# Transformer trunk: four feed-forward blocks, an attention mixer, a matrix-memory mixer

A Trainium2 kernel in raw Bass, and a series of changes to it. Each change is traced through the code, then its result is given.

The kernel runs four feed-forward blocks around an even (attention and convolution) and an odd (memory and pooling) mixer, on five engine queues ordered only by counting semaphores. Weight chunks pass through a ring of four `raw` slots; the scalar engine makes the high half `wh`, the gpsimd engine the low half `wl`, and the tensor engine runs three passes per product into PSUM accumulator slots. In each up step the vector engine scales `gate` and `up`, the scalar engine applies Silu, the vector engine multiplies, and the result is split into `hh` and `hl`, 22 tiles each. Setup and mixer tensors, the bias `table` among them, are laid over the later tiles of `hh` and `hl`, so waits must keep their lifetimes apart. `table` goes out to `table_dram` before the first block writes over it and comes back later as skewed bias views.

## The inputs

The reference program's inputs, by name, type and shape:

~~~text
x: float32 [1, 512, 1024]
meta_tokens: float32 [16, 1024]
rel_bias: float32 [32, 8]
norm_gains: float32 [2, 3, 1024]
final_norm: float32 [1024]
ffn_w_gate: float32 [2, 2, 1024, 2816]
ffn_w_up: float32 [2, 2, 1024, 2816]
ffn_w_down: float32 [2, 2, 2816, 1024]
ev_w_in: float32 [1, 1024, 2304]
ev_conv_w: float32 [1, 3, 512]
ev_sinks: float32 [1, 8]
ev_w_out: float32 [1, 1024, 1024]
od_w_in: float32 [1, 1024, 2568]
od_b_gates: float32 [1, 8]
od_pool_w: float32 [1, 4, 128, 128]
od_pool_scale: float32 [1, 512]
od_w_out: float32 [1, 1024, 1024]
~~~

## The kernel

This version passes the check below. Parts that the changes do not touch are left out, as marked.

~~~python
import concourse.bass as bass
from concourse import mybir
from contextlib import ExitStack
F32 = mybir.dt.float32
F32R = mybir.dt.float32r
ALU = mybir.AluOpType
ACT = mybir.ActivationFunctionType
AX = mybir.AxisListType
P = 128
D_MODEL = 1024
D_FF = 2816
N_META = 16
SEQ = 512
L = N_META + SEQ
EPS = 1e-6
NEG = -1e30
KT = D_MODEL // P
FT = D_FF // P
HALF = L // 2
RING = 4
CW = 8 * P
DOWN_PARTS = ((0, 8), (8, 15), (15, 22))
CHUNKS_UP, CHUNKS_DOWN = 2 * FT, 3 * KT
CHUNKS_FFN = CHUNKS_UP + CHUNKS_DOWN
TILES_FFN = 2 * FT + KT
EV_TILES = 18
OD_TILES = 21
CHUNK, TILE = {}, {}
# ... lines 29 to 34 left out
CHUNKS, TILES = _n, _t
def acc_slot(tile):
    for name, count in (("ev_in", EV_TILES), ("od_in", OD_TILES)):
        if TILE[name] <= tile < TILE[name] + count and tile - TILE[name] >= 4:
            return (tile - TILE[name]) % 2
    name = max((n for n in TILE if TILE[n] <= tile), key=lambda n: TILE[n])
    return (tile - TILE[name]) % 4
def tiles_before(tile):
    return max([u + 1 for u in range(tile) if acc_slot(u) == acc_slot(tile)], default=0)
HD = 64
TABLE = 320
REL0 = 191
KEYS = 208
GROUPS = [(None, 0)] + [(b, hh) for b in range(4) for hh in range(2)]
MH = 4
MC = 4
M_SCALE = float(P) ** -0.5
POOL_WINDOWS = (2, 4, 8, 16)
A_SLOT, A2_SLOT, B_SLOT, C_SLOT = (4, 8, 11, 14), (6, 9, 12, 15), (7, 10, 13, 16), (8, 11, 14, 17)
POOL_BANK = (4, 7, 4, 7)
def head_place(hh_i, e):
    return 2 * (hh_i + e // 4) + e % 2, e // 2 % 2
def head_slot_keys(b):
    if b is None:
        return N_META, 0, 0
    if b == 0:
        return N_META, P, N_META
    return N_META, 3 * HD, N_META + HD * (2 * b - 1)
def trunk(nc, x_dram, gains, w_gu, w_dn, ev_in, ev_out, od_in, od_out, conv_w, sinks, rel_bias, gate_b, pool_w,
          pool_scale, ident_in, onehot_in, causal_in, sel_in, out):
    table_dram = nc.dram_tensor("bias_table", [P, 8, TABLE], F32, kind="Internal").ap()
    with ExitStack() as ctx:
        def sb(name, shape, dt=F32):
            return ctx.enter_context(nc.sbuf_tensor(name, shape, dt))
        def sem(name):
            return ctx.enter_context(nc.semaphore(name))
# ... lines 71 to 91 left out
        hidden_at = (nc.sbuf_base + 31) // 32 * 32
        sb("hidden_region", [P, 2 * FT * L + 8])
        hh = nc.alloc_sbuf_tensor_at("hh", [P, FT, L], F32R, offset=hidden_at)
        hl = nc.alloc_sbuf_tensor_at("hl", [P, FT, L], F32R, offset=hidden_at + FT * row)
        def arena(base):
            at = [base + KT * row]
            def place(name, shape, dt=F32):
                size = 4
                for s in shape[1:]:
                    size *= s
                t = nc.alloc_sbuf_tensor_at(name, shape, dt, offset=at[0])
                at[0] += (size + 31) // 32 * 32
                assert at[0] <= base + FT * row, name
                return t
            return place
# ... lines 107 to 109 left out
        rb_sb = su("rb_sb", [32, 8])
        table = su("table", [P, 8, TABLE])
        ev0, ev1 = arena(hidden_at), arena(hidden_at + FT * row)
        qT = ev0("qT", [P, 4, L])
        kT = ev0("kT", [P, L])
# ... lines 115 to 120 left out
        conv_b = ev0("conv_b", [P, L])
        bias_mm = ev1("bias_mm", [N_META, 8, N_META])
        bias_0 = ev1("bias_0", [P, 8, P + N_META])
        bias_n = ev1("bias_n", [P, 8, KEYS])
# ... lines 125 to 130 left out
        zbuf = spare[:, 0, :]
        od0, od1 = arena(hidden_at), arena(hidden_at + FT * row)
        mkT = od0("mkT", [P, 2, L])
        mvT = od0("mvT", [P, 2, L])
# ... lines 135 to 160 left out
        psum = ctx.enter_context(nc.psum_tensor("psum", [P, 8, 512], F32))
        x_in = [sem(f"x_in{j}") for j in range(4)]
        const_in = sem("const_in")
        raw_in = [sem(f"raw_in{j}") for j in range(RING)]
        table_out, bias_in, odd_in, stored = sem("table_out"), sem("bias_in"), sem("odd_in"), sem("stored")
        ones_set, rbrep_set = sem("ones_set"), sem("rbrep_set")
        table_done, table_ready = sem("table_done"), sem("table_ready")
        wh_ready, wl_ready, chunk_done = sem("wh_ready"), sem("wl_ready"), sem("chunk_done")
        acc_free = sem("acc_free")
        xh_ready, xl_ready = sem("xh_ready"), sem("xl_ready")
        sq_ready, ss_ready, ss_zero = sem("sq_ready"), sem("ss_ready"), sem("ss_zero")
        stat_done, var_ready, root_ready, rms_ready = sem("stat_done"), sem("var_ready"), sem("root_ready"), sem("rms_ready")
        silu_ready, prod_ready, hh_ready, hl_ready = sem("silu_ready"), sem("prod_ready"), sem("hh_ready"), sem("hl_ready")
        out_ready, final_x = sem("out_ready"), sem("final_x")
        act_step, dve_step, pool_step = sem("act_step"), sem("dve_step"), sem("pool_step")
# ... lines 176 to 188 left out
        block = ctx.enter_context(nc.Block())
        def two(ap2d, real=False):
            return ap2d[:, N_META:L] if real else ap2d.rearrange("p (a b) -> p a b", a=2)
        def acc(slot, real=False):
            return psum[:, 2 * slot, 0:SEQ] if real else psum[:, 2 * slot:2 * slot + 2, 0:HALF]
        def parts(slot, real=False):
            if real:
                return [(psum[:, 2 * slot, 0:SEQ], slice(N_META, L))]
            return [(psum[:, 2 * slot + j, 0:HALF], slice(HALF * j, HALF * (j + 1))) for j in range(2)]
        def f32(ap):
            return ap.bitcast(F32)
        def gain(v, m):
            return g_sb[:, bass.ds(KT * v + m, 1)]
        def real_from(name):
            return name in ("od_out", "ffn3")
        @block.sync
        def _(sp):
            def load(n, src, cols=CW, lap=0):
                slot = n % RING
                if n >= RING:
                    sp.wait_ge(wl_ready, lap * RING + n - RING + 1)
                sp.dma_start(raw[:, slot, 0:cols], src).then_inc(raw_in[slot], 16)
            def ffn_loads(q):
                base = CHUNK[f"ffn{q}"]
                first = 0
                if q == 0:
                    for c in range(RING):
                        load(c, w_gu[c])
                    first = 1
                    sp.wait_ge(table_ready, 2)
                    sp.dma_start(table_dram, table[:, :, :]).then_inc(table_out, 16)
                with sp.Fori(first, CHUNKS_UP // RING) as i:
                    for c in range(RING):
                        slot = (base + c) % RING
                        sp.wait_ge(wl_ready, i * RING + (base + c - RING + 1))
                        sp.dma_start(raw[:, slot, :], w_gu[q * CHUNKS_UP + i * RING + c]).then_inc(raw_in[slot], 16)
                with sp.Fori(0, 2) as i:
                    for j in range(4):
                        for part, (k0, k1) in enumerate(DOWN_PARTS):
                            n = base + CHUNKS_UP + 3 * j + part
                            sp.wait_ge(wl_ready, i * 12 + (n - RING + 1))
                            sp.dma_start(raw[:, n % RING, 0:(k1 - k0) * P],
                                         w_dn[q * KT + i * 4 + j, :, k0 * P:k1 * P]).then_inc(raw_in[n % RING], 16)
            ffn_loads(0)
            for s in range(8):
                load(CHUNK["ev_in"] + s, ev_in[s])
            sp.wait_ge(table_out, 16)
            sp.wait_ge(chunk_done, CHUNK["ev_in"])
            def skewed(rows, first, count):
                return bass.AP(tensor=table_dram.tensor, offset=first,
                               ap=[[8 * TABLE - 1, rows], [TABLE, 8], [1, count]])
            sp.dma_start(bias_mm[:, :, :], skewed(N_META, REL0, N_META)).then_inc(bias_in, 16)
            sp.dma_start(bias_0[:, :, :], skewed(P, REL0 - N_META, P + N_META)).then_inc(bias_in, 16)
            sp.dma_start(bias_n[:, :, N_META:KEYS], skewed(P, REL0 - HD, 3 * HD)).then_inc(bias_in, 16)
            for s in range(8, EV_TILES):
                load(CHUNK["ev_in"] + s, ev_in[s])
            for s in range(KT):
                load(CHUNK["ev_out"] + s, ev_out[s])
            ffn_loads(1)
            ffn_loads(2)
            for s in range(8):
                load(CHUNK["od_in"] + s, od_in[s])
            sp.wait_ge(chunk_done, CHUNK["od_in"])
            sp.dma_start(causal[:, :], causal_in).then_inc(odd_in, 16)
            sp.dma_start(sel[:, :, :], sel_in).then_inc(odd_in, 16)
            sp.dma_start(poolw_sb[:, :, :], pool_w).then_inc(odd_in, 16)
            for s in range(8, OD_TILES):
                load(CHUNK["od_in"] + s, od_in[s])
            for s in range(KT):
                load(CHUNK["od_out"] + s, od_out[s])
            ffn_loads(3)
            for m in range(KT):
                sp.wait_ge(out_ready, m + 1)
                sp.dma_start(out[m], x[:, m, N_META:L]).then_inc(stored, 16)
            sp.wait_ge(stored, 16 * KT)
        @block.scalar
        def _(act):
            def high(n, lap=0):
                slot, more = n % RING, lap
                act.wait_ge(raw_in[slot], more * 16 + 16 * (n // RING + 1))
                if n >= RING:
                    act.wait_ge(chunk_done, more * RING + (n - RING + 1))
                act.activation(wh[:, slot, :], raw[:, slot, :], ACT.Copy).then_inc(wh_ready, 1)
            def next_high(n, lap=0):
                if n + RING < CHUNKS:
                    high(n + RING, lap)
            def split_x(v, m, real=False):
                lo = N_META if real else 0
                act.activation(xh[:, m, lo:L], x[:, m, lo:L], ACT.Copy, scale=gain(v, m)).then_inc(xh_ready, 1)
            def root(v, real=False):
                act.wait_ge(var_ready, v + 1)
                lo = N_META if real else 0
                act.activation(rms[:, lo:L], rms[:, lo:L], ACT.Sqrt).then_inc(root_ready, 1)
            def up_step(q, j, i, first=False):
                name = f"ffn{q}"
                n, t, f = CHUNK[name] + 2 * j, TILE[name] + 2 * j, FT * q + j
                lo = N_META if real_from(name) else 0
                next_high(n, i)
                if first:
                    next_high(n + 1, i)
                    root({0: 0, 1: 2, 2: 3, 3: 5}[q], real_from(name))
                act.wait_ge(acc_free, i * 4 + (t + 1))
                act.activation(gate[:, lo:L], gate[:, lo:L], ACT.Silu).then_inc(silu_ready, 1)
                if not first:
                    next_high(n + 1, i)
                act.wait_ge(prod_ready, i * 2 + (f + 1))
                act.activation(hh[:, i * 2 + j, lo:L], up[:, lo:L], ACT.Copy).then_inc(hh_ready, 1)
            def down_step(q, v, j, i, last=False):
                name = f"ffn{q}"
                n, t = CHUNK[name] + CHUNKS_UP + 3 * j, TILE[name] + 2 * FT + j
                for part in range(3):
                    if last:
                        next_high(n + 12 * i + part)
                    else:
                        high3(n + part, i)
                if v is not None:
                    act.wait_ge(acc_free, i * 4 + (t + 1))
                    split_x(v, i * 4 + j, real_from(name))
            def high3(n, i):
                slot = n % RING
                act.wait_ge(raw_in[slot], i * 48 + 16 * ((n + RING) // RING + 1))
                act.wait_ge(chunk_done, i * 12 + (n + 1))
                act.activation(wh[:, slot, :], raw[:, slot, :], ACT.Copy).then_inc(wh_ready, 1)
            def ffn(q, v):
                up_step(q, 0, 0, first=True)
                up_step(q, 1, 0)
                with act.Fori(1, FT // 2) as i:
                    up_step(q, 0, i)
                    up_step(q, 1, i)
                if q == 3:
                    for i in range(2):
                        for j in range(4):
                            down_step(q, None, j, i, last=True)
                else:
                    with act.Fori(0, 2) as i:
                        for j in range(4):
                            down_step(q, v, j, i)
            def out_step(name, v, m):
                next_high(CHUNK[name] + m)
                act.wait_ge(acc_free, TILE[name] + m + 1)
                split_x(v, m, real_from(name))
            act.dma_start(g_sb[:, :], gains).then_inc(const_in, 16)
            for j in range(4):
                act.dma_start(x[:, 2 * j:2 * j + 2, :], x_dram[:, 2 * j:2 * j + 2, :]).then_inc(x_in[j], 16)
                if j == 0:
                    for dst, src in ((onehot[:, :], onehot_in), (rb_sb[:, :], rel_bias)):
                        act.dma_start(dst, src).then_inc(const_in, 16)
            for dst, src in ((ident[:, :], ident_in), (sink_sb[:, :], sinks), (conv_sb[:, :], conv_w),
                             (pools_sb[:, :], pool_scale), (gateb_sb[:, :], gate_b)):
                act.dma_start(dst, src).then_inc(const_in, 16)
            act.wait_ge(const_in, 16 * 8)
            for m in range(KT):
                act.wait_ge(x_in[m // 2], 16)
                split_x(0, m)
                if m == 0:
                    high(0)
            for n in range(1, RING):
                high(n)
            act.wait_ge(table_out, 16)
            ffn(0, 1)
            for s in range(EV_TILES):
                next_high(CHUNK["ev_in"] + s)
                if s == 2:
                    root(1)
                if s == 6:
                    act.wait_ge(vt_done, 1)
                    act.activation(v_near[:, :, :], psum[:, 6, :], ACT.Copy).then_inc(vt_ready, 1)
                    act.activation(v_far[:, 0:3, :], psum[0:80, 7, 0:3 * P], ACT.Copy).then_inc(vt_ready, 1)
                    act.activation(v_far[0:N_META, 3, :], psum[0:N_META, 7, 3 * P:4 * P], ACT.Copy).then_inc(vt_ready, 1)
                if 8 <= s < 17:
                    i = s - 8
                    b, hh_i = GROUPS[i]
                    act.wait_ge(pv_done, i + 1)
                    if b is None:
                        act.activation(hh[:, 0:4, 0:N_META], psum[:, 6, 0:4 * N_META], ACT.Copy).then_inc(at_h, 1)
                    else:
                        q0 = N_META + P * b
                        act.activation(hh[:, 2 * hh_i:2 * hh_i + 2, q0:q0 + P], psum[:, 6, 0:2 * P],
                                       ACT.Copy).then_inc(at_h, 1)
                if 5 <= s < 14:
                    i = s - 5
                    b, hh_i = GROUPS[i]
                    nq, nh = (N_META, 8) if b is None else (P, 4)
                    nk = sum(head_slot_keys(b)[:2])
                    act.wait_ge(top_ready, i + 1)
                    for e in range(nh):
                        row_p = probs[0:nq, i % 3, e * nk:(e + 1) * nk]
                        act.activation(row_p, row_p, ACT.Exp, bias=top[0:nq, i % 3, e:e + 1],
                                       accum_out=total[0:nq, i % 3, e:e + 1])
                    act.activation(sink_e[0:nq, i % 3, 0:nh], sink_e[0:nq, i % 3, 0:nh], ACT.Exp).then_inc(exp_ready, 1)
                if 7 <= s < 16:
                    i = s - 7
                    b, hh_i = GROUPS[i]
                    act.wait_ge(pt_done, i + 1)
                    if b is None:
                        act.activation(pt_far[0:N_META, 0:P], psum[0:N_META, 7, 0:P], ACT.Copy).then_inc(pt_ready, 1)
                    else:
                        far = N_META if b == 0 else 80
                        act.activation(pt_far[0:far, :], psum[0:far, 7, :], ACT.Copy).then_inc(pt_ready, 1)
                        act.activation(pt_near[:, :], psum[:, 6, :], ACT.Copy).then_inc(pt_ready, 1)
# ... lines 389 to 396 left out
            for s in range(OD_TILES):
# ... lines 398 to 400 left out
                if s == 3:
# ... lines 402 to 406 left out
                    act.wait_ge(act_step, 2)
                    act.activation(f, f, ACT.Ln, bias=1.0).then_inc(softplus_ready, 1)
                if s == 4:
                    act.wait_ge(rows_ready, 1)
                    for c in range(MC):
                        t0 = N_META + P * c
                        act.activation(r_w[:, t0:t0 + P], r_negm[:, t0:t0 + P], ACT.Exp, bias=m_prev[:, c + 1:c + 2])
                        if c < MC - 1:
                            act.activation(r_ws[:, t0:t0 + P], r_a[:, t0:t0 + P], ACT.Exp, bias=neg_end[:, c + 1:c + 2])
                    act.activation(r_ws[:, 0:N_META], r_a[:, 0:N_META], ACT.Exp, bias=neg_end[:, 0:1])
                    act.activation(r_b[:, N_META:L], r_b[:, N_META:L], ACT.Exp, scale=-1.0).then_inc(rowexp_ready, 1)
                if s in C_SLOT:
# ... lines 419 to 447 left out
            ffn(3, None)
            root(6, real=True)
        @block.gpsimd
        def _(pool):
            steps = [0]
            def link(ins):
                steps[0] += 1
                ins.then_inc(pool_step, 1)
                pool.wait_ge(pool_step, steps[0])
            def low(n, more=0):
                slot = n % RING
                pool.wait_ge(wh_ready, more + (n + 1))
                pool.tensor_tensor(wl[:, slot, :], raw[:, slot, :], f32(wh[:, slot, :]), ALU.subtract).then_inc(wl_ready, 1)
            def next_low(n, more=0):
                if n + RING < CHUNKS:
                    low(n + RING, more)
            def clear_ss(v):
                if v:
                    pool.wait_ge(stat_done, v)
                pool.memset(ss[:, :], 0.0).then_inc(ss_zero, 1)
                pool.wait_ge(ss_zero, v + 1)
            def square(v, m, real=False):
                lo = N_META if real else 0
                pool.tensor_tensor(sq[:, lo:L], x[:, m, lo:L], x[:, m, lo:L], ALU.mult).then_inc(sq_ready, 1)
                pool.wait_ge(sq_ready, m + (KT * v + 1))
                pool.tensor_tensor(ss[:, lo:L], ss[:, lo:L], sq[:, lo:L], ALU.add).then_inc(ss_ready, 1)
                pool.wait_ge(ss_ready, m + (KT * v + 1))
            def ffn(q, v):
                name = f"ffn{q}"
                base, t = CHUNK[name], TILE[name] + 2 * FT
                with pool.Fori(0, FT // 2) as i:
                    for c in range(4):
                        next_low(base + c, i * 4)
                clear_ss(v)
                if q == 3:
                    for m in range(KT):
                        for part in range(3):
                            next_low(base + CHUNKS_UP + 3 * m + part)
                        pool.wait_ge(acc_free, t + m + 1)
                        square(v, m, real=True)
                else:
                    with pool.Fori(0, 2) as i:
                        for j in range(4):
                            for part in range(3):
                                next_low(base + CHUNKS_UP + 3 * j + part, i * 12)
                            pool.wait_ge(acc_free, i * 4 + (t + j + 1))
                            square(v, i * 4 + j)
# ... lines 495 to 550 left out
            pool.wait_ge(yd_l, 4)
            clear_ss(5)
            for m in range(KT):
                next_low(CHUNK["od_out"] + m)
                pool.wait_ge(acc_free, TILE["od_out"] + m + 1)
                square(5, m, real=True)
            ffn(3, 6)
        @block.vector
        def _(dve):
            steps = [0]
            def link(ins):
                steps[0] += 1
                ins.then_inc(dve_step, 1)
                dve.wait_ge(dve_step, steps[0])
            def low_x(v, m, real=False):
                lo = N_META if real else 0
                dve.wait_ge(xh_ready, m + (KT * v + 1))
                dve.scalar_tensor_tensor(out=xl[:, m, lo:L], in0=x[:, m, lo:L], scalar=gain(v, m),
                                         in1=f32(xh[:, m, lo:L]), op0=ALU.mult, op1=ALU.subtract).then_inc(xl_ready, 1)
            def norm(v, slot, real=False):
                r = two(rms[:, :], real)
                dve.wait_ge(stat_done, v + 1)
                dve.tensor_scalar(r, acc(slot, real), 1.0 / D_MODEL, EPS, ALU.mult, ALU.add).then_inc(var_ready, 1)
                dve.wait_ge(root_ready, v + 1)
                lo = N_META if real else 0
                dve.reciprocal(rms[:, lo:L], rms[:, lo:L]).then_inc(rms_ready, 1)
                dve.wait_ge(rms_ready, v + 1)
            def scaled(dst, slot, real=False):
                return dve.tensor_tensor(dst, acc(slot, real), two(rms[:, :], real), ALU.mult)
            def residual(m, slot, factor, real=False):
                xm = two(x[:, m, :], real)
                return dve.scalar_tensor_tensor(out=xm, in0=acc(slot, real), scalar=factor, in1=xm,
                                                op0=ALU.mult, op1=ALU.add)
            def up_step(q, j, i):
                name = f"ffn{q}"
                real = real_from(name)
                lo = N_META if real else 0
                n, t, f, slot = CHUNK[name] + 2 * j, TILE[name] + 2 * j, FT * q + j, 2 * j
                dve.wait_ge(chunk_done, i * 4 + (n + 1))
                dve.wait_ge(hl_ready, i * 2 + f)
                scaled(two(gate[:, :], real), slot, real).then_inc(acc_free, 1)
                dve.wait_ge(chunk_done, i * 4 + (n + 2))
                scaled(two(up[:, :], real), slot + 1, real).then_inc(acc_free, 1)
                dve.wait_ge(silu_ready, i * 2 + (f + 1))
                dve.wait_ge(acc_free, i * 4 + (t + 2))
                dve.tensor_tensor(up[:, lo:L], gate[:, lo:L], up[:, lo:L], ALU.mult).then_inc(prod_ready, 1)
                dve.wait_ge(hh_ready, i * 2 + (f + 1))
                dve.tensor_tensor(hl[:, i * 2 + j, lo:L], up[:, lo:L], f32(hh[:, i * 2 + j, lo:L]),
                                  ALU.subtract).then_inc(hl_ready, 1)
            def ffn(q, v_in, v_out):
                name = f"ffn{q}"
                real = real_from(name)
                norm(v_in, 3, real)
                with dve.Fori(0, FT // 2) as i:
                    up_step(q, 0, i)
                    up_step(q, 1, i)
                n = CHUNK[name] + CHUNKS_UP
                with dve.Fori(0, 2) as i:
                    for j in range(4):
                        dve.wait_ge(chunk_done, i * 12 + (n + 3 * j + 3))
                        residual(i * 4 + j, j, 0.5, real).then_inc(acc_free, 1)
                        if q < 3:
                            low_x(v_out, i * 4 + j)
            def out_step(name, v, m):
                dve.wait_ge(chunk_done, CHUNK[name] + m + 1)
                residual(m, m % 4, 1.0, real_from(name)).then_inc(acc_free, 1)
                low_x(v, m, real_from(name))
            dve.memset(ones[:, :], 1.0).then_inc(ones_set, 1)
            dve.wait_ge(ones_set, 1)
            dve.wait_ge(const_in, 16 * 8)
            for e in range(8):
                last = dve.tensor_scalar(rb_rep[:, e, :], ones[0:32, :], rb_sb[:, e:e + 1], None, ALU.mult)
            last.then_inc(rbrep_set, 1)
            for r in range(2):
                for m in range(4 * r, 4 * r + 4):
                    dve.wait_ge(x_in[m // 2], 16)
                    low_x(0, m)
                dve.wait_ge(table_done, r + 1)
                dve.tensor_copy(table[:, 4 * r:4 * r + 4, :], psum[:, 4:8, 0:TABLE]).then_inc(table_ready, 1)
            dve.wait_ge(table_ready, 2)
            dve.tensor_copy(rb_far[:, :], table[:, :, 0])
            ffn(0, 0, 1)
            def softmax_scores(i):
                b, hh_i = GROUPS[i]
                nq, nh = (N_META, 8) if b is None else (P, 4)
                nk = sum(head_slot_keys(b)[:2])
                if b is not None:
                    scores = psum[:, 4:6, :].rearrange("p b (h k) -> p (b h) k", h=2)[:, :, 0:nk]
                    bias = (bias_0 if b == 0 else bias_n)[:, 4 * hh_i:4 * hh_i + 4, :]
                pr = probs[0:nq, i % 3, 0:nh * nk].rearrange("p (h k) -> p h k", h=nh)
                sk = sink_sb[0:nq, 4 * hh_i:4 * hh_i + nh]
                tp = top[0:nq, i % 3, 0:nh]
                dve.wait_ge(s_done, i + 1)
                if b is None:
                    for half in range(2):
                        view = "p (g a t) k -> p g a t k"
                        last = dve.scalar_tensor_tensor(
                            out=pr.rearrange(view, g=2, a=2)[:, :, half],
                            in0=psum[0:nq, 4 + half, 0:4 * nk].rearrange("p (g t k) -> p g t k", g=2, t=2),
                            scalar=HD ** -0.5, in1=bias_mm[:, :, :].rearrange(view, g=2, a=2)[:, :, half],
                            op0=ALU.mult, op1=ALU.add)
                    last.then_inc(s_used, 1)
                else:
                    dve.scalar_tensor_tensor(out=pr, in0=scores, scalar=HD ** -0.5, in1=bias, op0=ALU.mult,
                                             op1=ALU.add).then_inc(s_used, 1)
                dve.wait_ge(s_used, i + 1)
                link(dve.tensor_reduce(tp, pr, AX.X, ALU.max))
                link(dve.tensor_tensor(tp, tp, sk, ALU.max))
                link(dve.tensor_scalar(tp, tp, -1.0, None, ALU.mult))
                dve.tensor_tensor(sink_e[0:nq, i % 3, 0:nh], sk, tp, ALU.add).then_inc(top_ready, 1)
            def softmax_probs(i):
                b, hh_i = GROUPS[i]
                nq, nh = (N_META, 8) if b is None else (P, 4)
                nk = sum(head_slot_keys(b)[:2])
                tt = total[0:nq, i % 3, 0:nh]
                dve.wait_ge(exp_ready, i + 1)
                link(dve.tensor_tensor(tt, tt, sink_e[0:nq, i % 3, 0:nh], ALU.add))
                link(dve.reciprocal(tt, tt))
                for e in range(nh):
                    row_p = probs[0:nq, i % 3, e * nk:(e + 1) * nk]
                    last = dve.tensor_scalar(row_p, row_p, total[0:nq, i % 3, e:e + 1], None, ALU.mult)
                last.then_inc(probs_ready, 1)
            def attention_low(i):
                b, hh_i = GROUPS[i]
                dve.wait_ge(at_h, i + 1)
                if b is None:
                    t0, w, k0, nt = 0, N_META, 0, 4
                else:
                    t0, w, k0, nt = N_META + P * b, P, 2 * hh_i, 2
                src = psum[:, 6, 0:nt * w].rearrange("p (t w) -> p t w", t=nt)
                dve.tensor_tensor(hl[:, k0:k0 + nt, t0:t0 + w], src, f32(hh[:, k0:k0 + nt, t0:t0 + w]),
                                  ALU.subtract).then_inc(at_l, 1)
            def conv(j):
                dve.wait_ge(z_ready, j + 1)
                dve.wait_ge(acc_free, TILE["ev_in"] + 8 + 3 * j + 1)
                y = conv_x[:, :]
                link(dve.tensor_scalar(y, zbuf[:, 0:L], conv_sb[:, 3 * j:3 * j + 1], None, ALU.mult))
                for tap in (1, 2):
                    link(dve.scalar_tensor_tensor(out=y, in0=zbuf[:, tap:tap + L], scalar=conv_sb[:, 3 * j + tap:3 * j + tap + 1],
                                                  in1=y, op0=ALU.mult, op1=ALU.add))
                dve.tensor_tensor(conv_b[:, :], y, conv_b[:, :], ALU.mult).then_inc(conv_ready, 1)
            def conv_low(j):
                dve.wait_ge(cv_h, j + 1)
                dve.tensor_tensor(hl[:, 4 + j, :], conv_b[:, :], f32(hh[:, 4 + j, :]), ALU.subtract).then_inc(cv_l, 1)
# ... lines 695 to 767 left out
            def memory_out(h):
                dve.wait_ge(abs_ready, h + 1)
                dve.wait_ge(floor_ready, h + 1)
                link(dve.tensor_tensor(den[:, :], den[:, :], floor[:, :], ALU.max))
                link(dve.reciprocal(den[:, :], den[:, :]))
                dve.tensor_tensor(h_mem[:, h, :], psum[:, 5, :], den[:, :], ALU.mult).then_inc(h_ready, 1)
            norm(4, 3)
            for s in range(OD_TILES):
# ... lines 776 to 782 left out
                elif s < 13:
# ... lines 784 to 786 left out
                    if which == 2:
                        dve.tensor_tensor(mqT[:, h % 2, :], acc(slot, True), rms[:, N_META:L], ALU.mult).then_inc(acc_free, 1)
                    else:
                        scaled(two((mkT, mvT)[which][:, h % 2, :]), slot).then_inc(acc_free, 1)
                elif s < 17:
                    if s > 13:
                        dve.wait_ge(pool_ready, s - 13)
                    scaled(two(pool_u[:, :]), slot).then_inc(acc_free, 1)
                else:
                    scaled(two(o_sig[:, :], True), slot, True).then_inc(acc_free, 1)
                if s == 0:
                    gate_rows()
# ... lines 799 to 825 left out
            ffn(3, 5, None)
            norm(6, 0, True)
            for m in range(KT):
                dve.scalar_tensor_tensor(out=x[:, m, N_META:L], in0=x[:, m, N_META:L], scalar=gain(6, m),
                                         in1=rms[:, N_META:L], op0=ALU.mult, op1=ALU.mult).then_inc(out_ready, 1)
        @block.tensor
        def _(pe):
            def passes(outs, slot, col, rh, rl, k, start, stop):
                w = slice(col * P, (col + 1) * P)
                for p, (weights, moving) in enumerate(((wh, rh), (wh, rl), (wl, rh))):
                    for dst, tok in outs:
                        last = pe.matmul(dst, weights[:, slot, w], moving[:, k, tok],
                                         start=start and p == 0, stop=stop and p == 2)
                return last
            def from_x(n, tile, v=None, more=0, real=False, first=False):
                pe.wait_ge(wl_ready, more + (n + 1))
                outs = parts(acc_slot(tile), real)
                for k in range(KT):
                    if first:
                        pe.wait_ge(xl_ready, KT * v + k + 1)
                    last = passes(outs, n % RING, k, xh, xl, k, k == 0, k == KT - 1)
                last.then_inc(chunk_done, 1)
            def sums(v, slot, real=False):
                pe.wait_ge(ss_ready, KT * (v + 1))
                pe.wait_ge(ones_set, 1)
                for dst, tok in parts(slot, real):
                    last = pe.matmul(dst, ones[:, :], ss[:, tok], start=True, stop=True)
                last.then_inc(stat_done, 1)
            def free(tile):
                if tiles_before(tile):
                    pe.wait_ge(acc_free, tiles_before(tile))
            def ffn(q, v):
                name = f"ffn{q}"
                real = real_from(name)
                base, t = CHUNK[name], TILE[name]
                for c in range(4):
                    free(t + c)
                    if c == 2 and q == 0:
                        pe.wait_ge(table_ready, 2)
                    if c == 3:
                        pe.wait_ge(var_ready, v + 1)
                    from_x(base + c, t + c, v, real=real, first=c == 0)
                    if c == 0 and q == 0:
                        table_products(1)
                    if c == 1:
                        if q == 0:
                            pe.wait_ge(table_ready, 2)
                        free(t + 3)
                        sums(v, 3, real)
                with pe.Fori(1, FT // 2) as i:
                    for c in range(4):
                        pe.wait_ge(acc_free, i * 4 + (t + c - 3))
                        from_x(base + c, t + c, more=i * 4, real=real)
                base, t = base + CHUNKS_UP, t + 2 * FT
                with pe.Fori(0, 2) as i:
                    for j in range(4):
                        pe.wait_ge(acc_free, i * 4 + (t + j - 3))
                        for part, (k0, k1) in enumerate(DOWN_PARTS):
                            n = base + 3 * j + part
                            pe.wait_ge(wl_ready, i * 12 + (n + 1))
                            pe.wait_ge(hl_ready, FT * q + min(k1, FT - 1))
                            for k in range(k0, k1):
                                if k == FT - 1:
                                    pe.wait_ge(hl_ready, FT * (q + 1))
                                last = passes(parts(j, real), n % RING, k - k0, hh, hl, k, k == 0, k == FT - 1)
                            last.then_inc(chunk_done, 1)
            def mixed(name, m, ready, real=False):
                n, t = CHUNK[name] + m, TILE[name] + m
                free(t)
                pe.wait_ge(wl_ready, n + 1)
                for k in range(KT):
                    if m == 0:
                        ready(k)
                    last = passes(parts(acc_slot(t), real), n % RING, k, hh, hl, k, k == 0, k == KT - 1)
                last.then_inc(chunk_done, 1)
            def table_products(r):
                pe.wait_ge(rbrep_set, 1)
                if r:
                    pe.wait_ge(table_ready, 1)
                for e in range(4):
                    last = pe.matmul(psum[:, 4 + e, 0:TABLE], rb_rep[:, 4 * r + e, :], onehot[:, :], start=True, stop=True)
                last.then_inc(table_done, 1)
            pe.wait_ge(const_in, 16 * 8)
            table_products(0)
            ffn(0, 0)
            def v_transposes():
                pe.wait_ge(acc_free, TILE["ev_in"] + 6)
                pe.wait_ge(far_ready, 1)
                for b in range(4):
                    t0 = N_META + P * b
                    pe.transpose(psum[:, 6, P * b:P * (b + 1)], vT[:, t0:t0 + P], ident[:, :])
                for b in range(3):
                    pe.transpose(psum[0:80, 7, P * b:P * (b + 1)], far_src[:, b, :], ident[:, :])
                pe.transpose(psum[0:N_META, 7, 3 * P:4 * P], vT[:, 0:N_META], ident[:, :]).then_inc(vt_done, 1)
            def scores(i):
                b, hh_i = GROUPS[i]
                near_first = head_slot_keys(b)
                pe.wait_ge(acc_free, TILE["ev_in"] + 5)
                if i:
                    pe.wait_ge(s_used, i)
                for e in range(8 if b is None else 4):
                    tile, half = head_place(hh_i, e)
                    rows = slice(HD * half, HD * (half + 1))
# ... lines 929 to 959 left out
            def pt_count(i):
                return sum(1 if GROUPS[u][0] is None else 2 for u in range(i))
# ... lines 962 to 997 left out
            def even_ready(k):
                if k == 0:
                    pe.wait_ge(at_l, len(GROUPS))
                elif k >= 4:
                    pe.wait_ge(cv_l, k - 3)
# ... lines 1003 to 1006 left out
            def turn_columns():
                pe.wait_ge(rowexp_ready, 1)
                pe.wait_ge(acc_free, TILE["od_in"] + 4)
                for c in range(MC):
                    t0 = N_META + P * c
                    pe.transpose(psum[:, 5, MH * c:MH * (c + 1)], r_a[:, t0:t0 + P], ident[0:MH, 0:MH])
                    if c < 3:
                        pe.transpose(psum[:, 5, MH * (4 + c):MH * (5 + c)], r_ws[:, t0:t0 + P], ident[0:MH, 0:MH])
                pe.transpose(psum[0:N_META, 5, MH * 7:MH * 8], r_ws[:, 0:N_META], ident[0:MH, 0:MH]).then_inc(cols_done, 1)
# ... lines 1016 to 1029 left out
            def spread(h):
                pe.wait_ge(odd_in, 48)
                pe.wait_ge(cols_ready, 2)
                pe.wait_ge(tok_ready, 3 * (h + 1))
                if h:
                    pe.wait_ge(h_ready, h)
                pe.matmul(psum[:, 5, :], sel[:, h, :], r_negm[:, N_META:L], start=True, stop=True)
                pe.matmul(psum[:, 6, :], sel[:, h, :], r_w[:, N_META:L], start=True, stop=True)
                pe.matmul(psum[:, 4, :], sel[:, h, :], r_b[:, N_META:L], start=True, stop=True)
                pe.transpose(psum[0:N_META, 7, 0:P], mvT[:, h % 2, 0:N_META], ident[:, :]).then_inc(spread_done, 1)
# ... lines 1040 to 1055 left out
            def memory(h):
                pe.wait_ge(sd_ready, h + 1)
                pe.wait_ge(state_ready, h + 1)
                for c in range(MC):
                    tok = slice(P * c, P * (c + 1))
                    pe.matmul(psum[:, 5, tok], v_tok[:, c, :], decay[:, c, :], start=True, stop=False)
                    pe.matmul(psum[:, 5, tok], state[:, c, 0:P], q_w[:, tok], start=False, stop=True)
                    pe.matmul(psum[:, 6, tok], ones[:, :], decay[:, c, :], start=True, stop=False)
                    last = pe.matmul(psum[:, 6, tok], state[:, c, P:2 * P], q_w[:, tok], start=False, stop=True)
                last.then_inc(num_done, 1)
            def pooled(g):
                pe.wait_ge(pool_ready, g + 1)
                if g == 0:
                    pe.wait_ge(floor_ready, 4)
                elif g == 1:
                    pe.wait_ge(state_ready, 4)
                else:
                    pe.wait_ge(po_l, g - 1)
                pe.matmul(psum[:, POOL_BANK[g], :], poolw_sb[:, g, :], pool_d[g % 2][:, N_META:L],
                          start=True, stop=True).then_inc(pool_done, 1)
            for s in range(OD_TILES):
                t = TILE["od_in"] + s
# ... lines 1078 to 1097 left out
            def odd_ready(k):
                if k < 4:
                    pe.wait_ge(po_l, k + 1)
                else:
                    pe.wait_ge(yd_l, k - 3)
# ... lines 1103 to 1107 left out
def kernel(x, meta_tokens, rel_bias, norm_gains, final_norm, ffn_w_gate, ffn_w_up, ffn_w_down, ev_w_in, ev_conv_w,
# ... lines 1109 to 1114 left out
    def tiles(w):
        k, m = w.shape
        return np.ascontiguousarray(w.reshape(k // P, P, m // P, P).transpose(2, 1, 0, 3).reshape(m // P, P, k))
    def columns(v):
        return v.reshape(-1, P).T
# ... lines 1120 to 1162 left out
    for name, a in data.items():
        name = f"in_{name}"
        arrays[name] = np.ascontiguousarray(a)
        args.append(nc.dram_tensor(name, arrays[name].shape, mybir.dt.from_np(arrays[name].dtype), kind="ExternalInput").ap())
    args.append(nc.dram_tensor("out", (KT, P, SEQ), F32, kind="ExternalOutput").ap())
# ... lines 1168 to 1172 left out
~~~

## The check

Each version is built for the chip and then run in the instruction-level simulator with its race detector on. The run must end, and the outputs must be finite and agree with the reference within bounds. A version can fail by a data race (a PSUM bank conflict among them), a semaphore race, a deadlock, NaN or inf, wrong values, a read of memory that it has not written, or a refusal by the build. The simulator fills memory that was never written with NaN and refuses most reads of bytes that still belong to an earlier tile.

## Change 1, to the kernel above

~~~diff
--- before.py
+++ after.py
@@ -581,13 +581,14 @@
                 xm = two(x[:, m, :], real)
                 return dve.scalar_tensor_tensor(out=xm, in0=acc(slot, real), scalar=factor, in1=xm,
                                                 op0=ALU.mult, op1=ALU.add)
-            def up_step(q, j, i):
+            def up_step(q, j, i, first=False):
                 name = f"ffn{q}"
                 real = real_from(name)
                 lo = N_META if real else 0
                 n, t, f, slot = CHUNK[name] + 2 * j, TILE[name] + 2 * j, FT * q + j, 2 * j
                 dve.wait_ge(chunk_done, i * 4 + (n + 1))
-                dve.wait_ge(hl_ready, i * 2 + f)
+                if f or not first:
+                    dve.wait_ge(hl_ready, i * 2 + f)
                 scaled(two(gate[:, :], real), slot, real).then_inc(acc_free, 1)
                 dve.wait_ge(chunk_done, i * 4 + (n + 2))
                 scaled(two(up[:, :], real), slot + 1, real).then_inc(acc_free, 1)
@@ -601,7 +602,9 @@
                 name = f"ffn{q}"
                 real = real_from(name)
                 norm(v_in, 3, real)
-                with dve.Fori(0, FT // 2) as i:
+                up_step(q, 0, 0, first=True)
+                up_step(q, 1, 0, first=True)
+                with dve.Fori(1, FT // 2) as i:
                     up_step(q, 0, i)
                     up_step(q, 1, i)
                 n = CHUNK[name] + CHUNKS_UP
~~~

The change peels the first pass of the vector engine's `ffn` loop into two `up_step` calls, starts `Fori` at 1, and skips the `hl_ready` wait where `first` is set and `f` is 0. Two things are to be checked: whether the skipped wait leaves every overwrite of `gate` and `up` ordered, and whether the peeled calls and the loop together run each `up_step` once with unchanged thresholds.

`f` is `FT * q + j` with `FT` 22, so `if f or not first` is false only for `q` 0, `j` 0 in a peeled call. The wait dropped there would have been `hl_ready` at least 0, which an unincremented semaphore already meets, so it ordered nothing. The next call has `f` 1 and waits for the first call's subtraction, the last reader of `up`. That subtraction follows `hh_ready`, which the scalar engine raises after `prod_ready`, so the Silu and the product have finished with `gate`. For `q` 1 to 3 `f` starts at 22, 44 and 66, and the wait stays. Every overwrite remains ordered.

The peeled calls cover `i` 0 with `j` 0 and 1. `Fori(1, FT // 2)` makes 10 trips of two steps, so 2 + 20 = 22 steps run per block. In the loop `first` is False and `hl_ready` is always awaited. The peeled `chunk_done` thresholds for the gate chunks are `n + 1`; trip 1 asks for `n + 5`, one trip of four chunks later. The scalar engine's own peeled steps supply the same `silu_ready` and `hh_ready` counts.

Verdict: it passes the check.

Result: the version passed the check.

## Change 2, to the kernel above

This one passes the check and is taken as given; a later change starts from it.

~~~diff
--- before.py
+++ after.py
@@ -634,7 +634,10 @@
                 b, hh_i = GROUPS[i]
                 nq, nh = (N_META, 8) if b is None else (P, 4)
                 nk = sum(head_slot_keys(b)[:2])
-                if b is not None:
+                if b is None:
+                    scores = psum[0:nq, 4, 0:nh * nk].rearrange("p (h k) -> p h k", h=nh)
+                    bias = bias_mm[:, :, :]
+                else:
                     scores = psum[:, 4:6, :].rearrange("p b (h k) -> p (b h) k", h=2)[:, :, 0:nk]
                     bias = (bias_0 if b == 0 else bias_n)[:, 4 * hh_i:4 * hh_i + 4, :]
                 pr = probs[0:nq, i % 3, 0:nh * nk].rearrange("p (h k) -> p h k", h=nh)
~~~

## Change 3, on top of change 2

~~~diff
--- before.py
+++ after.py
@@ -587,7 +587,6 @@
                 lo = N_META if real else 0
                 n, t, f, slot = CHUNK[name] + 2 * j, TILE[name] + 2 * j, FT * q + j, 2 * j
                 dve.wait_ge(chunk_done, i * 4 + (n + 1))
-                dve.wait_ge(hl_ready, i * 2 + f)
                 scaled(two(gate[:, :], real), slot, real).then_inc(acc_free, 1)
                 dve.wait_ge(chunk_done, i * 4 + (n + 2))
                 scaled(two(up[:, :], real), slot + 1, real).then_inc(acc_free, 1)
~~~

The change removes the `hl_ready` wait from the vector engine's `up_step`, so that a step no longer waits for the previous step's subtraction into `hl`. Two things are to be checked: whether that subtraction has finished reading `up` before the next `scaled` write to `up`, and whether the Silu and the product have finished with `gate` before the next `scaled` write to `gate`.

Step 0 of the first block ends with a subtraction that reads `up[:, lo:L]` and raises `hl_ready` to 1. Step 1, `up_step(q, 1, i)` in trip 0, now waits for `chunk_done` 3, writes `gate` from slot 2, waits for `chunk_done` 4 and writes `up` from slot 3. The tensor engine fills slots 2 and 3 after `wl_ready`, `table_ready` and `var_ready`, none of which comes from step 0. The last step-0 wait on the vector queue, `hh_ready` 1, precedes the subtraction. So no wait orders the new write of `up` after that read, and the two race.

The VectorE page of the Trainium skill measures stale reads after writes and finds them gone with one instruction between. Here a write follows a read with the `gate` write between, so what is broken is the race detector's rule, which counts waits.

For `gate`, the Silu is covered by `silu_ready`. The product raises `prod_ready`, the scalar engine awaits it before its copy, and the vector engine awaits `hh_ready`. That buffer stays ordered; `up` does not.

Verdict: it fails with a data race.

Result: the version failed with a data race.

~~~text
RaceCondition: Single-core race (core 0)
WRITE(up) without proper synchronization with prior op READ(up) which is DVE instruction #26, but this WRITE is only synchronized with DVE instructions through #25.
Prior Instruction I-3185 : DVE TensorTensor out=[dt.float32r@hl_50_set:R[DVE_tmp_3192][[11616, 128], [1, 528]]] in=[dt.float32@up_set:[[528, 128], [1, 528]], dt.float32@hh_49_set:R[DVE_tmp_3190][[11616, 128], [1, 528]]] op=AluOpType.subtract  update:S[hl_ready]++1
Current Instruction I-3201 : DVE TensorTensor wait:S[chunk_done]>=R[DVE_tmp_3198] out=[dt.float32@up_set:[[528, 128], [1, 528]]] in=[dt.float32@psum_set+3072:[[4096, 128], [512, 2], [1, 264]], dt.float32@rms_set:[[528, 128], [1, 528]]] op=AluOpType.mult  update:S[acc_free]++1
~~~

## Change 4, on top of change 1

~~~diff
--- before.py
+++ after.py
@@ -602,9 +602,7 @@
                 name = f"ffn{q}"
                 real = real_from(name)
                 norm(v_in, 3, real)
-                up_step(q, 0, 0, first=True)
-                up_step(q, 1, 0, first=True)
-                with dve.Fori(1, FT // 2) as i:
+                with dve.Fori(0, FT // 2) as i:
                     up_step(q, 0, i)
                     up_step(q, 1, i)
                 n = CHUNK[name] + CHUNKS_UP
~~~

The change replaces the two peeled `up_step` calls and the loop from 1 with one `Fori` from 0, leaving the `first` parameter at its default. Two things are to be checked: whether every step, with `first` False, waits for all earlier `hl_ready` increments before it overwrites `gate` and `up`, and whether the loop's first pass can meet its `hl_ready` threshold in each `ffn`.

Both calls in the loop leave `first` False, so `if f or not first` is true for every `f` and the wait is always issued. Its threshold `i * 2 + f` is 22q + 2i + j, the number of steps that precede this one. Each earlier step added one to `hl_ready` from its subtraction, the last reader of `up`. That subtraction follows `hh_ready`, which the scalar engine raises after awaiting `prod_ready`; the product itself follows `silu_ready`. One count therefore covers every reader of `gate` and `up` in the earlier up steps before either is overwritten.

On the first pass `i` is 0 and the thresholds are 22q and 22q + 1. For `q` 0 the first is 0, met by a semaphore with no increments. For `q` 1 to 3 the earlier blocks each ran 11 trips of two steps, giving 22, 44 and 66. The second threshold adds only the `j` 0 step of the same pass, which stands earlier on the queue. The scalar engine peels its first pass but also makes 2 + 20 = 22 steps, so the `silu_ready` and `hh_ready` counts agree and every threshold can be met.

Verdict: it passes the check.

Result: the version passed the check.

## Change 5, to the kernel above

~~~diff
--- before.py
+++ after.py
@@ -230,6 +230,8 @@
                             sp.dma_start(raw[:, n % RING, 0:(k1 - k0) * P],
                                          w_dn[q * KT + i * 4 + j, :, k0 * P:k1 * P]).then_inc(raw_in[n % RING], 16)
             ffn_loads(0)
+            sp.wait_ge(table_ready, 2)
+            sp.dma_start(table_dram, table[:, :, :]).then_inc(table_out, 16)
             for s in range(8):
                 load(CHUNK["ev_in"] + s, ev_in[s])
             sp.wait_ge(table_out, 16)
@@ -344,7 +346,6 @@
                     high(0)
             for n in range(1, RING):
                 high(n)
-            act.wait_ge(table_out, 16)
             ffn(0, 1)
             for s in range(EV_TILES):
                 next_high(CHUNK["ev_in"] + s)
@@ -587,7 +588,6 @@
                 lo = N_META if real else 0
                 n, t, f, slot = CHUNK[name] + 2 * j, TILE[name] + 2 * j, FT * q + j, 2 * j
                 dve.wait_ge(chunk_done, i * 4 + (n + 1))
-                dve.wait_ge(hl_ready, i * 2 + f)
                 scaled(two(gate[:, :], real), slot, real).then_inc(acc_free, 1)
                 dve.wait_ge(chunk_done, i * 4 + (n + 2))
                 scaled(two(up[:, :], real), slot + 1, real).then_inc(acc_free, 1)
~~~

The change adds a `table` to `table_dram` transfer after `ffn_loads(0)`, keeping the one inside it, and removes the scalar engine's `table_out` wait and the `hl_ready` wait in `up_step`. Two things are to be checked: whether `table` stays intact until every transfer has read it, and whether `table_out` at 16 means that all writes to `table_dram` have landed before the `skewed` reads.

The last load of `ffn_loads(0)` waits for `wl_ready` 12 + (55 - 4 + 1) = 64, which needs `chunk_done` 60. `chunk_done` 47 already needs `hl_ready` 22. All tiles of `hh` and `hl` are thus written before the added transfer is issued, and `table` under them is not intact. The two transfers raise `table_out` to 32, while `sp.wait_ge(table_out, 16)` accepts the first alone. The added transfer's read of `table` is a fault, and it comes at the end of the first block.

An earlier one decides. In trip 0, step 0's subtraction reads `up` and raises `hl_ready`. Step 1 then waits only for `chunk_done` 3 and 4 before `scaled(two(up[:, :], real), slot + 1, real)` writes `up`. The last step-0 wait, `hh_ready` 1, comes before the subtraction, so no wait orders that read before the write. For `up` it is the race detector's rule that is broken.

Steps 0 and 1 write `hh` tiles 0 and 1, below `base + KT * row` where arena tensors start. The race on `up` is met at the fourth chunk, before any table fault.

Verdict: it fails with a data race.

Result: the version failed with a data race.

~~~text
RaceCondition: Single-core race (core 0)
WRITE(up) without proper synchronization with prior op READ(up) which is DVE instruction #26, but this WRITE is only synchronized with DVE instructions through #25.
Prior Instruction I-3186 : DVE TensorTensor out=[dt.float32r@hl_50_set:R[DVE_tmp_3193][[11616, 128], [1, 528]]] in=[dt.float32@up_set:[[528, 128], [1, 528]], dt.float32@hh_49_set:R[DVE_tmp_3191][[11616, 128], [1, 528]]] op=AluOpType.subtract  update:S[hl_ready]++1
Current Instruction I-3202 : DVE TensorTensor wait:S[chunk_done]>=R[DVE_tmp_3199] out=[dt.float32@up_set:[[528, 128], [1, 528]]] in=[dt.float32@psum_set+3072:[[4096, 128], [512, 2], [1, 264]], dt.float32@rms_set:[[528, 128], [1, 528]]] op=AluOpType.mult  update:S[acc_free]++1
~~~

## Change 6, to the kernel above

~~~diff
--- before.py
+++ after.py
@@ -230,6 +230,8 @@
                             sp.dma_start(raw[:, n % RING, 0:(k1 - k0) * P],
                                          w_dn[q * KT + i * 4 + j, :, k0 * P:k1 * P]).then_inc(raw_in[n % RING], 16)
             ffn_loads(0)
+            sp.wait_ge(table_ready, 2)
+            sp.dma_start(table_dram, table[:, :, :]).then_inc(table_out, 16)
             for s in range(8):
                 load(CHUNK["ev_in"] + s, ev_in[s])
             sp.wait_ge(table_out, 16)
@@ -344,7 +346,6 @@
                     high(0)
             for n in range(1, RING):
                 high(n)
-            act.wait_ge(table_out, 16)
             ffn(0, 1)
             for s in range(EV_TILES):
                 next_high(CHUNK["ev_in"] + s)
~~~

The change adds a `table` to `table_dram` transfer after `ffn_loads(0)`, keeping the one inside it, and removes the scalar engine's `table_out` wait before `ffn(0, 1)`. Two things are to be checked: whether no write to `hh` or `hl` reaches the bytes of `table` before each transfer has read them, and whether `sp.wait_ge(table_out, 16)` orders the `skewed` reads after every write to `table_dram`.

`table` lies over tiles that the first block fills. The added transfer follows the last load of `ffn_loads(0)`, which waits for `wl_ready` 12 + (55 - 4 + 1) = 64. That low half needs `wh_ready` 64, and `high3` makes that high half after `chunk_done` 60. Chunk 46, the last part of the first down tile, is finished after `pe.wait_ge(hl_ready, FT * (q + 1))`, a count of 22, and each subtraction follows its `hh` copy. So all 22 tiles of `hh` and `hl` are written before the added transfer reads `table`. `sp.wait_ge(table_ready, 2)` was met before those writes and protects nothing. The transfer inside `ffn_loads(0)` is issued before the loads of chunk 4 and later, so before any tile over `table` is written. The bytes now belong to the hidden tensors, and the read is refused; a chip would store hidden values in `table_dram`.

Each transfer adds 16 to `table_out`, 32 in all. `sp.wait_ge(table_out, 16)` is met by the first alone, so that wait does not by itself order the `skewed` reads after the added write. The refused read comes first, since a transfer reads its source before it writes `table_dram`.

Verdict: it reads memory that it has not written, or goes out of bounds.

Result: the version read memory that it had not written, or went out of bounds.

~~~text
RuntimeError: Attempt to read data for sbuf tensor table_54 (id: 32) accessed memory that's potentially conflicting with
  - hh_49 (line 94, 
~~~
